# Earlier placement of the stick-breaking half of the output projection inside the attention pipeline

A Trainium2 kernel in raw Bass, reviewed for correctness before it was run.

## The reference

~~~python
import math
import jax, jax.numpy as jnp
from jax import lax
import numpy as np
D_MODEL = 1024
BATCH = 1
SEQ = 512
DEPTH = 1
HEAD_DIM = 64
FOX_HEADS = 8
SB_HEADS = 8
FOX_WIDTH = FOX_HEADS * HEAD_DIM
SB_WIDTH = SB_HEADS * HEAD_DIM
MIX_WIDTH = FOX_WIDTH + SB_WIDTH
IN_COLS = 3 * FOX_WIDTH + FOX_HEADS + 3 * SB_WIDTH
Q_BLOCK = 128
FORGET_BIAS_INIT = 3.0
N_EXPERTS = 32
TOP_K = 4
D_FF = D_MODEL
SWIGLU_LIMIT = 7.0
SWIGLU_ALPHA = 1.702
EXPERT_BLOCK = 128
NORM_EPS = 1e-5
kernel_name = "hybrid_fox_stickbreak_moe_layer"
def rmsnorm(x, g):
    xf = x.astype(jnp.float32)
    y = xf * lax.rsqrt(jnp.mean(xf * xf, axis=-1, keepdims=True) + NORM_EPS)
    return (y * g.astype(jnp.float32)).astype(x.dtype)
def to_query_blocks(t):
    b, s, h, d = t.shape
    return t.reshape(b, s // Q_BLOCK, Q_BLOCK, h, d).transpose(1, 0, 2, 3, 4)
def from_query_blocks(t):
    nb, b, qb, h, d = t.shape
    return t.transpose(1, 0, 2, 3, 4).reshape(b, nb * qb, h * d)
def forgetting_attention(q, k, v, log_f):
    b, s, h, d = q.shape
    scale = 1.0 / math.sqrt(d)
    c = jnp.cumsum(log_f.astype(jnp.float32), axis=1).transpose(0, 2, 1)
    nb = s // Q_BLOCK
    c_q = c.reshape(b, h, nb, Q_BLOCK).transpose(2, 0, 1, 3)
    kpos = jnp.arange(s)
    def block(args):
        qb, cqb, i = args
        logits = jnp.einsum('bqhd,bkhd->bhqk', qb, k).astype(jnp.float32) * scale
        logits = logits + cqb[..., None] - c[:, :, None, :]
        qpos = i * Q_BLOCK + jnp.arange(Q_BLOCK)
        causal = kpos[None, :] <= qpos[:, None]
        logits = jnp.where(causal, logits, -jnp.inf)
        p = jax.nn.softmax(logits, axis=-1).astype(v.dtype)
        return jnp.einsum('bhqk,bkhd->bqhd', p, v)
    out = lax.map(block, (to_query_blocks(q), c_q, jnp.arange(nb)))
    return from_query_blocks(out)
def stick_breaking_attention(q, k, v):
    b, s, h, d = q.shape
    scale = 1.0 / math.sqrt(d)
    nb = s // Q_BLOCK
    kpos = jnp.arange(s)
    def block(args):
        qb, i = args
        z = jnp.einsum('bqhd,bkhd->bhqk', qb, k).astype(jnp.float32) * scale
        qpos = i * Q_BLOCK + jnp.arange(Q_BLOCK)
        strict = kpos[None, :] < qpos[:, None]
        log_beta = jax.nn.log_sigmoid(z)
        log_1m = jnp.where(strict, jax.nn.log_sigmoid(-z), 0.0)
        suffix = lax.cumsum(log_1m, axis=3, reverse=True) - log_1m
        a = jnp.where(strict, jnp.exp(log_beta + suffix), 0.0).astype(v.dtype)
        return jnp.einsum('bhqk,bkhd->bqhd', a, v)
    out = lax.map(block, (to_query_blocks(q), jnp.arange(nb)))
    return from_query_blocks(out)
def moe_ffn(h, w_router, b_router, w_gate_up, b_gate_up, w_down, b_down):
    t, d = h.shape
    n_assign = t * TOP_K
    logits = (h @ w_router).astype(jnp.float32) + b_router.astype(jnp.float32)
    top_vals, top_idx = lax.top_k(logits, TOP_K)
    gates = jax.nn.softmax(top_vals, axis=-1).astype(h.dtype)
    flat_e = top_idx.reshape(-1)
    flat_tok = jnp.arange(n_assign, dtype=jnp.int32) // TOP_K
    flat_w = gates.reshape(-1)
    order = jnp.argsort(flat_e)
    sorted_e = flat_e[order]
    sorted_tok = flat_tok[order]
    sorted_w = flat_w[order]
    counts = jnp.bincount(flat_e, length=N_EXPERTS)
    starts = jnp.cumsum(counts) - counts
    padded_counts = (counts + EXPERT_BLOCK - 1) // EXPERT_BLOCK * EXPERT_BLOCK
    padded_ends = jnp.cumsum(padded_counts)
    padded_starts = padded_ends - padded_counts
    rank = jnp.arange(n_assign) - starts[sorted_e]
    dest = padded_starts[sorted_e] + rank
    n_pad = (n_assign + N_EXPERTS * (EXPERT_BLOCK - 1) + EXPERT_BLOCK - 1) // EXPERT_BLOCK * EXPERT_BLOCK
    n_blocks = n_pad // EXPERT_BLOCK
    row_tok = jnp.full((n_pad,), t, dtype=jnp.int32).at[dest].set(sorted_tok)
    row_w = jnp.zeros((n_pad,), h.dtype).at[dest].set(sorted_w)
    block_start = jnp.arange(n_blocks) * EXPERT_BLOCK
    block_e = jnp.minimum(jnp.searchsorted(padded_ends, block_start, side='right'), N_EXPERTS - 1)
    h_pad = jnp.concatenate([h, jnp.zeros((1, d), h.dtype)], axis=0)
    xs = h_pad[row_tok].reshape(n_blocks, EXPERT_BLOCK, d)
    def expert_block(args):
        xb, e = args
        gu = xb @ w_gate_up[e] + b_gate_up[e]
        gate = jnp.minimum(gu[:, 0::2], SWIGLU_LIMIT)
        up = jnp.clip(gu[:, 1::2], -SWIGLU_LIMIT, SWIGLU_LIMIT)
        act = gate * jax.nn.sigmoid(SWIGLU_ALPHA * gate) * (up + 1.0)
        return act @ w_down[e] + b_down[e]
    ys = lax.map(expert_block, (xs, block_e)).reshape(n_pad, d)
    out = jax.ops.segment_sum(ys * row_w[:, None], row_tok, num_segments=t + 1)
    return out[:t]
def setup_inputs(seed: int = 0) -> dict:
    key = jax.random.key(seed)
    ks = jax.random.split(key, 16)
    f32 = jnp.float32
    nrm = lambda k, shp, s: jax.random.normal(k, shp, f32) * s
    return {
        "x": nrm(ks[0], (BATCH, SEQ, D_MODEL), 1.0),
        "attn_norm_g": 1.0 + nrm(ks[1], (D_MODEL,), 0.02),
        "w_in": nrm(ks[2], (D_MODEL, IN_COLS), D_MODEL ** -0.5),
        "b_forget": FORGET_BIAS_INIT + nrm(ks[3], (FOX_HEADS,), 0.1),
        "fox_out_g": 1.0 + nrm(ks[4], (FOX_WIDTH,), 0.02),
        "sb_out_g": 1.0 + nrm(ks[5], (SB_WIDTH,), 0.02),
        "w_out": nrm(ks[6], (MIX_WIDTH, D_MODEL), MIX_WIDTH ** -0.5),
        "ffn_norm_g": 1.0 + nrm(ks[7], (D_MODEL,), 0.02),
        "w_router": nrm(ks[8], (D_MODEL, N_EXPERTS), D_MODEL ** -0.5),
        "b_router": nrm(ks[9], (N_EXPERTS,), 0.01),
        "w_gate_up": nrm(ks[10], (N_EXPERTS, D_MODEL, 2 * D_FF), D_MODEL ** -0.5),
        "b_gate_up": nrm(ks[11], (N_EXPERTS, 2 * D_FF), 0.01),
        "w_down": nrm(ks[12], (N_EXPERTS, D_FF, D_MODEL), D_FF ** -0.5),
        "b_down": nrm(ks[13], (N_EXPERTS, D_MODEL), 0.01),
        "final_norm_g": 1.0 + nrm(ks[14], (D_MODEL,), 0.02),
    }
def reference(x, attn_norm_g, w_in, b_forget, fox_out_g, sb_out_g, w_out, ffn_norm_g,
              w_router, b_router, w_gate_up, b_gate_up, w_down, b_down, final_norm_g):
    b, s, d = x.shape
    for _ in range(DEPTH):
        h = rmsnorm(x, attn_norm_g)
        proj = h @ w_in
        o = 0
        q_a = proj[..., o:o + FOX_WIDTH].reshape(b, s, FOX_HEADS, HEAD_DIM); o += FOX_WIDTH
        k_a = proj[..., o:o + FOX_WIDTH].reshape(b, s, FOX_HEADS, HEAD_DIM); o += FOX_WIDTH
        v_a = proj[..., o:o + FOX_WIDTH].reshape(b, s, FOX_HEADS, HEAD_DIM); o += FOX_WIDTH
        f_logit = proj[..., o:o + FOX_HEADS]; o += FOX_HEADS
        q_b = proj[..., o:o + SB_WIDTH].reshape(b, s, SB_HEADS, HEAD_DIM); o += SB_WIDTH
        k_b = proj[..., o:o + SB_WIDTH].reshape(b, s, SB_HEADS, HEAD_DIM); o += SB_WIDTH
        v_b = proj[..., o:o + SB_WIDTH].reshape(b, s, SB_HEADS, HEAD_DIM)
        log_f = jax.nn.log_sigmoid((f_logit + b_forget).astype(jnp.float32))
        y_a = rmsnorm(forgetting_attention(q_a, k_a, v_a, log_f), fox_out_g)
        y_b = rmsnorm(stick_breaking_attention(q_b, k_b, v_b), sb_out_g)
        x = x + jnp.concatenate([y_a, y_b], axis=-1) @ w_out
        h2 = rmsnorm(x, ffn_norm_g).reshape(b * s, d)
        x = x + moe_ffn(h2, w_router, b_router, w_gate_up, b_gate_up, w_down, b_down).reshape(b, s, d)
    return rmsnorm(x, final_norm_g)
_drawn_inputs = setup_inputs
def setup_inputs(seed=0):
    import zlib
    import numpy as np
    out = dict(_drawn_inputs(seed))
    spreads = {}
    factors = {'b_gate_up': 8.0, 'b_down': 8.0, 'final_norm_g': 2.881}
    for name, (base, spread) in spreads.items():
        noise = np.random.default_rng([zlib.crc32(name.encode()), seed]).standard_normal(out[name].shape)
        drawn = base * np.exp(spread * noise) if base else spread * noise
        out[name] = __import__('jax').numpy.asarray(drawn.astype(out[name].dtype))
    for name, factor in factors.items():
        out[name] = (out[name] * factor).astype(out[name].dtype)
    return out
~~~

## The kernel before

This version passed the check below.

Parts that the change does not touch are left out, as marked.

~~~python
from contextlib import ExitStack
import concourse.bass as bass
from concourse import mybir
P = 128
D = 1024
SEQ = 512
NT = SEQ // P
KD = D // P
HEADS = 8
DH = 64
GW = HEADS * DH
NE = 32
TOPK = 4
FF = 1024
BLK = 104
FEW = 64
LIMIT = 7.0
ALPHA = 1.702
EPS = 1e-5
SCALE = 1.0 / DH ** 0.5
PIECE = 4096
SLOTS = 6
MIX_SLOTS = 4
MIX_PIECES = 8
TWICE = 3
EXTRA_MAX = SEQ * TOPK // BLK
MAXBLK = -(-SEQ // BLK)
NX = EXTRA_MAX + 2 + (NE + EXTRA_MAX) % 2
NI = NE + NX
FAR = 4096.0
NEG = -1e30
ALU = mybir.AluOpType
ACT = mybir.ActivationFunctionType
AX = mybir.AxisListType
# ... lines 35 to 38 left out
def hybrid_layer(nc, x, attn_norm_g, w_in, b_forget, fox_out_g, sb_out_g, w_out, ffn_norm_g,
                 w_router, b_router, w_gate_up, b_gate_up, w_down, b_down, final_norm_g, out):
    ctx = ExitStack()
    with ctx:
        def sb(name, shape, dt=F32):
            return ctx.enter_context(nc.sbuf_tensor(name, shape, dt))
        def sem(name):
            return ctx.enter_context(nc.semaphore(name))
        h2_rows = nc.dram_tensor("h2_rows", [SEQ + P, D], F32, kind="Internal").ap()
        acc_rows = nc.dram_tensor("acc_rows", [SEQ + P, D], F32, kind="Internal").ap()
        negc_rows = nc.dram_tensor("negc_rows", [HEADS, SEQ], F32, kind="Internal").ap()
# ... lines 50 to 161 left out
        bank = [ctx.enter_context(nc.psum_tensor(f"bank{i}", [P, 512], F32)) for i in range(8)]
# ... lines 163 to 205 left out
        probT_a = sem("probT_a")
        pv_done = sem("pv_done")
        y_ready = sem("y_ready")
        scaled = sem("scaled")
        sq_ready = sem("sq_ready")
        sq_summed = sem("sq_summed")
        ssy_done = sem("ssy_done")
        rstdy = sem("rstdy")
        op_done = sem("op_done")
        x1_ready = sem("x1_ready")
        ss1 = sem("ss1")
        h2_ready = sem("h2_ready")
        h2t_done = sem("h2t_done")
        h2t_read = sem("h2t_read")
        rt_done = sem("rt_done")
        gl_ready = sem("gl_ready")
        mask_ready = sem("mask_ready")
        rank_done = sem("rank_done")
        count_ready = sem("count_ready")
        items_ready = sem("items_ready")
        sel_ready = sem("sel_ready")
        idx_done = sem("idx_done")
        idx_ready = sem("idx_ready")
        gathered = sem("gathered")
        xt_done = sem("xt_done")
        xt_ready = sem("xt_ready")
        gu_done = sem("gu_done")
        gu_used = sem("gu_used")
        g_ready = sem("g_ready")
        s_ready = sem("s_ready")
        act_ready = sem("act_ready")
        half_done = sem("half_done")
        down_done = sem("down_done")
        rows_done = sem("rows_done")
        esel_ready = sem("esel_ready")
        rows_read = sem("rows_read")
        bias_ready = sem("bias_ready")
        rel_ready = sem("rel_ready")
        u_step = sem("u_step")
        now_ready = sem("now_ready")
        pad_step = sem("pad_step")
        paused = sem("paused")
        rt_read = sem("rt_read")
        msq_ready = sem("msq_ready")
        root_ready = sem("root_ready")
        y0_ready = sem("y0_ready")
        y1_ready = sem("y1_ready")
        scattered = sem("scattered")
        fin_in = sem("fin_in")
        ssf = sem("ssf")
        fin_ready = sem("fin_ready")
        stored = sem("stored")
        OFF_F = 3 * GW
        OFF_B = OFF_F + HEADS
        mix_cols = [OFF_B, OFF_B + GW, OFF_B + 2 * GW, 0, GW, 2 * GW]
        def mix_source(n):
            if n < 6:
                return w_in[:, mix_cols[n]:mix_cols[n] + GW].rearrange("(k p) c -> p k c", p=P)
            r = GW if n == 6 else 0
            return w_out[r:r + GW, :].rearrange("(k p) c -> p k c", p=P)
        def mix_tile(n):
            return part(ring[:, n % MIX_SLOTS, :], *((KD, 512) if n < 6 else (4, D)))
        odd_buf = [rows_buf[:], cols_buf[:], xres[:].rearrange("p t d -> p (t d)")]
        def gu_tile(q, odd):
            return part(odd_buf[q] if odd and q < TWICE else ring[:, q, :], KD, 512)
        def down_tile(h):
            return part(ring[:, 4 + h, :], 4, D)
        NU = 2 * HEADS * NT
        NPAIR = HEADS
        OUT_B_STEPS = [23, 24, 25, 27, 29, 31, 33, 34]
        def tile_of(u):
            r = u % 32
            return u // 32, 2 * (r // 8) + r % 2, (r % 8) // 2
        def prob_tile(u):
            return wk[:, 4 + u % 2, :] if u < 32 else wk[:, u % 4, :]
        block = ctx.enter_context(nc.Block())
        @block.sync
        def _(sp):
            xv = x[0].rearrange("(t p) d -> p t d", p=P)
            for t in range(NT):
                sp.dma_start(xres[:, t, :], xv[:, t, :]).then_inc(x_in[t], 16)
            for n in range(MIX_PIECES):
                if n >= MIX_SLOTS:
                    sp.wait_ge(proj_done, 4 * (n - MIX_SLOTS + 1))
                sp.dma_start(mix_tile(n), mix_source(n)).then_inc(landed[n % MIX_SLOTS], 16)
            def load_piece(e, j, odd):
                which = slice(e, e + 1) if isinstance(e, int) else bass.ds(e, 1)
                if j < 4:
                    src = w_gate_up[which, :, j * 512:(j + 1) * 512]
                    dst = gu_tile(j, odd)
                else:
                    src = w_down[which, (j - 4) * 512:(j - 3) * 512, :]
                    dst = down_tile(j - 4)
                sp.dma_start(dst, src.rearrange("a (k p) c -> p (a k) c", p=P)
                             ).then_inc((landed_odd if odd and j < TWICE else landed)[j], 16)
            for j in (0, 1):
                sp.wait_ge(proj_done, 4 * (4 + j + 1))
                load_piece(0, j, False)
            sp.wait_ge(y_ready, NPAIR)
            for j in (4, 5):
                load_piece(0, j, False)
            for j in (2, 3):
                sp.wait_ge(op_done, 2 * NT * (j - 1))
                load_piece(0, j, False)
            sp.wait_ge(op_done, 4 * NT)
            load_piece(1, 0, True)
            sp.wait_ge(gathered, 16)
            sp.wait_ge(h2_out, 16 * NT)
            load_piece(1, 1, True)
            sp.wait_ge(acc_out, 16 * NT)
            sp.wait_ge(h2t_done, 2 * NT)
            sp.wait_ge(h2_ready, NT)
            load_piece(1, 2, True)
            sp.wait_ge(items_ready, 1)
            sp.wait_ge(half_ready, 1)
            n_items = sp.value_load(n_items_sb[0:1, 0:1], min_val=NE, max_val=NE + EXTRA_MAX)
            def last_pieces(e, i):
                sp.wait_ge(gu_done, i * 4)
                load_piece(e, 3, False)
                sp.wait_ge(half_done, i)
                load_piece(e, 4, False)
                sp.wait_ge(down_done, i)
                load_piece(e, 5, False)
            with sp.Fori(2, n_items) as i:
                e = sp.value_load(item_e[0:1, bass.ds(i, 1)], min_val=0, max_val=NE - 1)
                e_before = sp.value_load(item_e[0:1, bass.ds(i - 1, 1)], min_val=0, max_val=NE - 1)
                odd = sp.value_load(item_odd[0:1, bass.ds(i, 1)], min_val=0, max_val=1)
                def first_pieces(is_odd):
                    for j in range(TWICE):
                        sp.wait_ge(gu_done, i * 4 + (j - 7))
                        load_piece(e, j, is_odd)
                with sp.If(odd):
                    first_pieces(True)
                with sp.Else():
                    first_pieces(False)
                last_pieces(e_before, i - 1)
            i_last = sp.value_load(n_items_sb[0:1, 1:2], min_val=NE - 1, max_val=NE + EXTRA_MAX - 1)
            e_last = sp.value_load(item_e[0:1, bass.ds(i_last, 1)], min_val=0, max_val=NE - 1)
            last_pieces(e_last, i_last)
# ... lines 345 to 450 left out
        def _(act):
# ... lines 452 to 495 left out
            def read_proj(n):
                act.wait_ge(proj_done, n + 1)
                ps = pj_bank[n % 2]
                g, c = n // 4, n % 4
                if g in (2, 5):
                    dst = v_sb[:, c, (GW if g == 2 else 0):(GW if g == 2 else 0) + GW]
                    ins = nc.scalar.copy(dst, ps[:, :])
                else:
                    slot = {0: 0, 1: 4, 3: 8, 4: 12}[g] + c
                    if g in (0, 3):
                        ins = nc.scalar.activation(qk[:, slot, :], ps[:, :], ACT.Copy, scale=SCALE)
                    else:
                        ins = nc.scalar.copy(qk[:, slot, :], ps[:, :])
                ins.then_inc(proj_read, 1)
            def soft(u):
                g, h, t = tile_of(u)
                w = (t + 1) * P
                act.wait_ge(score_done, u + 1)
                if u == 0:
                    act.wait_ge(pads_out, 16)
                    act.wait_ge(scattered, 16)
                if u >= 2:
                    act.wait_ge(arg_ready, u - 1)
                link(nc.scalar.activation(wk[:, u % 2, 0:w], sc_bank[u % 2][:, 0:w], ACT.Abs))
                link(nc.scalar.activation(wk[:, u % 2, 0:w], wk[:, u % 2, 0:w], ACT.Exp, scale=-1.0))
                nc.scalar.activation(wk[:, u % 2, 0:w], wk[:, u % 2, 0:w], ACT.Ln, bias=1.0).then_inc(softln, 1)
            def prob(u):
                g, h, t = tile_of(u)
                w = (t + 1) * P
                act.wait_ge(arg_ready, u + 1)
                p = prob_tile(u)[:, 0:w]
                if g == 0:
                    nc.scalar.activation(p, p, ACT.Exp).then_inc(prob_ready, 1)
                else:
                    c = u - 32
                    nc.scalar.activation(p, p, ACT.Exp, scale=-1.0,
                                         bias=nmax[:, c:c + 1], accum_out=rsum[:, c:c + 1]).then_inc(prob_ready, 1)
            def copy_probT(u):
                g, h, t = tile_of(u)
                w = (t + 1) * P
                act.wait_ge(probT_done, u + 1)
                act.wait_ge(pv_done, u // 2)
                nc.scalar.copy(wk[:, 6 + u % 2, 0:w], pt_bank[u % 2][:, 0:w]).then_inc(probT_a, 1)
            def square(c):
                act.wait_ge(pv_done, 4 * (c + 1))
                if c >= 2:
                    act.wait_ge(sq_summed, c - 1)
                nc.scalar.activation(sq[:, c % 2, :], pv_bank[c % 2][:, :], ACT.Square).then_inc(sq_ready, 1)
            for n in range(8):
                read_proj(n)
            forget()
            for n in range(NU // 2 + 3):
                if 1 <= n <= 16:
                    prob(2 * n - 1)
                if n < 16:
                    read_proj(8 + n)
                    soft(2 * n)
                    soft(2 * n + 1)
                    prob(2 * n)
                if n == 1:
                    negc_copy()
                for j in (0, 1):
                    if 16 <= n < NU // 2:
                        prob(2 * n + j)
                for j in (0, 1):
                    if 32 <= 2 * n - 2 + j < NU:
                        copy_probT(2 * n - 2 + j)
                if n >= 6 and (n - 6) % 4 == 0:
                    square((n - 6) // 4)
                if n == 22:
                    root(4, 4)
            root(8, 4)
            act.wait_ge(y_ready, NPAIR)
            act.dma_start(w_r, w_router.rearrange("(k p) c -> p k c", p=P)).then_inc(r_in, 16)
            for c in range(3):
                act.dma_start(bdown_sb[c * NE:(c + 1) * NE], b_down).then_inc(bdown_in, 16)
            for t in range(NT):
                act.wait_ge(x1_ready, 2 * NT + 2 * (t + 1))
                nc.scalar.activation(h2[:, t, :], xres[:, t, :], ACT.Square,
                                     accum_out=ssq[:, 12 + t:13 + t]).then_inc(ss1, 1)
                root(12 + t, 1)
                act.wait_ge(h2_ready, t + 1)
                act.dma_start(h2_rows[t * P:(t + 1) * P, :], h2[:, t, :]).then_inc(h2_out, 16)
            def gate_exp(t):
                act.wait_ge(gl_ready, t + 1)
                nc.scalar.activation(gexp[:, t, :], gexp[:, t, :], ACT.Exp).then_inc(y0_ready, 1)
            for t in range(NT):
                gate_exp(t)
            act.wait_ge(gathered, 16)
            for t in range(NT):
                act.dma_start(acc_rows[t * P:(t + 1) * P, :], xres[:, t, :]).then_inc(acc_out, 16)
            act.wait_ge(count_ready, 1)
            n_items = act.value_load(n_items_sb[0:1, 0:1], min_val=NE, max_val=NE + EXTRA_MAX)
            with act.Fori(0, n_items) as i:
                few = act.value_load(item_few[0:1, bass.ds(i, 1)], min_val=0, max_val=1)
                before_i = act.value_load(few_before[0:1, bass.ds(i, 1)], min_val=0, max_val=NE)
                def sigmoid(q):
                    act.wait_ge(g_ready, i * 4 + (q + 1))
                    nc.scalar.activation(stile[q % 2], gtile[q % 2], ACT.Sigmoid, scale=ALPHA).then_inc(s_ready, 1)
                with act.If(few):
                    for p in range(2):
                        act.wait_ge(rows_done, before_i * 2 + (p + 1))
                        nc.scalar.copy(gu_rows[:, p, :], pt_bank[p][:, :]).then_inc(rows_read, 1)
                        sigmoid(2 * p)
                        sigmoid(2 * p + 1)
                with act.Else():
                    for q in range(4):
                        sigmoid(q)
                act.wait_ge(down_done, i + 1)
                act.wait_ge(idx_ready, i + 3)
                act.wait_ge(scattered, i * 16 + 16)
                nc.scalar.activation(ysb[:, 0:512], pv_bank[0][0:BLK, :], ACT.Copy, scale=gate_now[:, 0:1]
                                     ).then_inc(y0_ready, 1)
            nc.scalar.preload_act_table_set("natural_log_exp_and_others")
            act.dma_start(fing, final_norm_g.rearrange("(a d) -> a d", a=1).to_broadcast([P, D])).then_inc(fing_in, 16)
            act.wait_ge(scattered, n_items * 16 + 16)
            for t in range(NT):
                act.dma_start(xres[:, t, :], acc_rows[t * P:(t + 1) * P, :]).then_inc(x_in[t], 16)
            for t in range(NT):
                act.wait_ge(x_in[t], 32)
                nc.scalar.activation(rows[:, t, :], xres[:, t, :], ACT.Square, accum_out=ssq[:, t:t + 1]).then_inc(ssf, 1)
                root(t, 1)
        @block.vector
        def _(dve):
            chain = [0]
            def link(ins):
                chain[0] += 1
                ins.then_inc(dstep, 1)
                dve.wait_ge(dstep, chain[0])
            rms_count = [0]
            def rms(col, n, width, src=None):
                c = slice(col, col + n)
                nc.vector.tensor_scalar(msq[:, c], ssq[:, c] if src is None else src, 1.0 / width, EPS, ALU.mult, ALU.add).then_inc(msq_ready, 1)
                rms_count[0] += 1
                dve.wait_ge(root_ready, rms_count[0])
                link(nc.vector.reciprocal(rstd[:, c], rstd[:, c]))
            for t in range(NT):
                dve.wait_ge(ssx, t + 1)
                rms(t, 1, D)
# ... lines 635 to 658 left out
                w = (t + 1) * P
                if g == 0:
                    dve.wait_ge(softln, u + 1)
                    z = sc_bank[u % 2][:, 0:w]
                    link(nc.vector.scalar_tensor_tensor(out=wk[:, 2, 0:w], in0=z, scalar=0.0, in1=wk[:, u % 2, 0:w],
                                                        op0=ALU.max, op1=ALU.add))
                    link(nc.vector.tensor_tensor_scan(out=wk[:, 3, w - 1::-1], data0=onesrow[:, 0:1].to_broadcast([P, w]),
                                                      data1=wk[:, 2, w - 1::-1], initial=0.0,
                                                      op0=ALU.mult, op1=ALU.add))
                    if u >= 2:
                        dve.wait_ge(probT_done, u - 1)
                    nc.vector.tensor_tensor(wk[:, 4 + u % 2, 0:w], z, wk[:, 3, 0:w], ALU.subtract).then_inc(arg_ready, 1)
                else:
                    c = u - 32
                    dve.wait_ge(score_done, u + 1)
                    if c == 0:
                        dve.wait_ge(negc_in, 16)
                    if c >= 4:
                        dve.wait_ge(probT_done, u - 3)
                    nc.vector.tensor_tensor_reduce(out=prob_tile(u)[:, 0:w], in0=sc_bank[u % 2][:, 0:w],
                                                   in1=negc[:, h, 0:w], scale=-1.0, scalar=3e38, op0=ALU.add,
                                                   op1=ALU.min, accum_out=nmax[:, c:c + 1]).then_inc(arg_ready, 1)
            def copy_probT(u):
                g, h, t = tile_of(u)
                w = (t + 1) * P
                dve.wait_ge(probT_done, u + 1)
                if u >= 2:
                    dve.wait_ge(pv_done, u // 2)
                nc.vector.tensor_copy(wk[:, 6 + u % 2, 0:w], pt_bank[u % 2][:, 0:w]).then_inc(probT_v, 1)
            def scale_prob(u):
                g, h, t = tile_of(u)
                c, w = u - 32, (t + 1) * P
                dve.wait_ge(prob_ready, u + 1)
                link(nc.vector.reciprocal(rinv[:, c:c + 1], rsum[:, c:c + 1]))
                nc.vector.tensor_scalar(prob_tile(u)[:, 0:w], prob_tile(u)[:, 0:w], rinv[:, c:c + 1], None, ALU.mult
                                        ).then_inc(scaled, 1)
            def read_y(c):
                dve.wait_ge(sq_ready, c + 1)
                k = (4 if c < 4 else 0) + c % 4
                nc.vector.tensor_scalar(yT[:, k, :], pv_bank[c % 2][:, :], g_mix[:, k:k + 1], None, ALU.mult
                                        ).then_inc(y_ready, 1)
            def norm_y(g):
                dve.wait_ge(ssy_done, g + 1)
                rms(4 + 4 * g, 4, GW, ssq_bank[g][:, 0:8].rearrange("p (t a) -> p t a", a=2)[:, :, 0])
            def read_op(m):
                g, t, half = m // 8, (m % 8) // 2, m % 2
                dve.wait_ge(op_done, m + 1)
                c = slice(half * 512, half * 512 + 512)
                nc.vector.scalar_tensor_tensor(out=xres[:, t, c], in0=pj_bank[m % 2][:, :],
                                               scalar=rstd[:, 4 + 4 * g + t:5 + 4 * g + t], in1=xres[:, t, c],
                                               op0=ALU.mult, op1=ALU.add).then_inc(x1_ready, 1)
            dve.wait_ge(tr_done, KD)
            for n in range(NU // 2 + 3):
                if n == 0:
                    read_bgu()
                    forget_z()
                for u in (2 * n - 2, 2 * n - 1):
                    if 32 <= u < NU:
                        scale_prob(u)
                for u in (2 * n, 2 * n + 1):
                    if u < NU:
                        arg(u)
                if n == 0:
                    forget_sum()
                for u in (2 * n - 2, 2 * n - 1):
                    if 0 <= u < 32:
                        copy_probT(u)
                if n >= 6 and (n - 6) % 4 == 0:
                    read_y((n - 6) // 4)
                if n == 22:
                    norm_y(0)
                if n - 1 in OUT_B_STEPS:
                    read_op(OUT_B_STEPS.index(n - 1))
            read_op(7)
            norm_y(1)
            def norm_1(t):
                dve.wait_ge(ss1, t + 1)
                rms(12 + t, 1, D)
                nc.vector.tensor_scalar(h2[:, t, :], xres[:, t, :], rstd[:, 12 + t:13 + t], None, ALU.mult
                                        ).then_inc(h2_ready, 1)
            def read_h2t(t):
                for hf in range(2):
                    dve.wait_ge(h2t_done, 2 * t + hf + 1)
                    nc.vector.tensor_tensor(h2T[:, 4 * hf:4 * hf + 4, t * P:(t + 1) * P],
                                            pt_bank[hf][:, :].rearrange("p (k c) -> p k c", c=P),
                                            g_ffn[:, 4 * hf:4 * hf + 4].rearrange("p (k a) -> p k a", a=1)
                                            .to_broadcast([P, 4, P]), ALU.mult).then_inc(h2t_read, 1)
            def route(ts):
                a, b = ts[0], ts[-1] + 1
                n = b - a
                dve.wait_ge(r_in, 32)
                for t in ts:
                    dve.wait_ge(rt_done, t + 1)
                    nc.vector.scalar_tensor_tensor(out=logits[:, t, :], in0=logit_bank[t][:, 0:NE],
                                                   scalar=rstd[:, 12 + t:13 + t], in1=br_b[:], op0=ALU.mult, op1=ALU.add
                                                   ).then_inc(rt_read, 1)
                for t in ts:
                    dve.wait_ge(rt_read, t + 1)
                    ins = nc.vector.max(top8[:, t, :], logits[:, t, :])
                link(ins)
                for t in ts:
                    ins = nc.vector.max_index(topi[:, t, :], top8[:, t, :], logits[:, t, :])
                link(ins)
                for t in ts:
                    nc.vector.tensor_scalar(gexp[:, t, :], top8[:, t, 0:TOPK], top8[:, t, 0:1], None, ALU.subtract
                                            ).then_inc(gl_ready, 1)
                link(nc.vector.tensor_copy(topk_places[:, a * TOPK:b * TOPK].rearrange("p (t k) -> p t k", k=TOPK),
                                           topi[:, a:b, 0:TOPK]))
                oh = onehot[:, a:b].rearrange("p t k e -> p (t k) e")
                link(nc.vector.tensor_tensor(
                    oh, iota[:, 0:NE].rearrange("p (b e) -> p b e", b=1).to_broadcast([P, n * TOPK, NE]),
                    topk_places[:, a * TOPK:b * TOPK].rearrange("p (k a) -> p k a", a=1).to_broadcast([P, n * TOPK, NE]),
                    ALU.is_equal))
                link(nc.vector.tensor_reduce(maskf[:, a:b, :], onehot[:, a:b].rearrange("p t k e -> p t e k"), AX.X,
                                             ALU.add))
                nc.vector.tensor_copy(maskb[:, a:b, :], maskf[:, a:b, :]).then_inc(mask_ready, n)
            def gates():
                dve.wait_ge(y0_ready, NT)
                link(nc.vector.tensor_reduce(gsum[:], gexp[:], AX.X, ALU.add))
                link(nc.vector.reciprocal(ginv[:], gsum[:]))
                link(nc.vector.tensor_tensor(gexp[:], gexp[:],
                                             ginv[:].rearrange("p (t a) -> p t a", a=1).to_broadcast([P, NT, TOPK]),
                                             ALU.mult))
                link(nc.vector.tensor_tensor(onehot_g.rearrange("p t k e -> p (t k) e"),
                                             onehot.rearrange("p t k e -> p (t k) e"),
                                             gexp[:].rearrange("p t (k a) -> p (t k) a", a=1)
                                             .to_broadcast([P, NT * TOPK, NE]), ALU.mult))
                link(nc.vector.tensor_reduce(gate_et[:].rearrange("p (e t) -> p t e", t=NT),
                                             onehot_g.rearrange("p t k e -> p t e k"), AX.X, ALU.add))
            for t in range(NT):
                read_op(8 + 2 * t)
                read_op(9 + 2 * t)
                if t >= 1:
                    read_h2t(t - 1)
                norm_1(t)
            read_h2t(NT - 1)
            route((0, 1))
            route((2, 3))
            dve.wait_ge(rank_done, 1)
# ... lines 798 to 936 left out
        def _(pe):
# ... lines 938 to 999 left out
                g, h, t = tile_of(u)
                if g == 0:
                    pe.wait_ge(prob_ready, u + 1)
                else:
                    pe.wait_ge(scaled, u - 31)
                if u >= 2:
                    if u - 2 < 32:
                        pe.wait_ge(probT_v, u - 1)
                    else:
                        pe.wait_ge(probT_a, u - 33)
                for s in range(t + 1):
                    last = nc.tensor.transpose(pt_bank[u % 2][:, s * P:(s + 1) * P],
                                               prob_tile(u)[:, s * P:(s + 1) * P], ident[:])
                last.then_inc(probT_done, 1)
            def attend(n):
                g, _, t = tile_of(2 * n)
                c = n // NT
                if g == 0:
                    pe.wait_ge(probT_v, 2 * n + 2)
                else:
                    pe.wait_ge(probT_a, 2 * n - 30)
                if t == 0 and c >= 2:
                    pe.wait_ge(y_ready, c - 1)
                pe.wait_ge(proj_read, 8 + t + 1 if g == 0 else 20 + t + 1)
                for s in range(t + 1):
                    for j in (0, 1):
                        o = (GW if g == 0 else 0) + tile_of(2 * n + j)[1] * DH
                        last = nc.tensor.matmul(pv_bank[c % 2][j * DH:(j + 1) * DH, t * P:(t + 1) * P],
                                                v_sb[:, s, o:o + DH], wk[:, 6 + j, s * P:(s + 1) * P],
                                                start=(s == 0), stop=(s == t))
                last.then_inc(pv_done, 1)
            def sum_squares(g):
                pe.wait_ge(sq_summed, 4 * (g + 1))
                for t in range(NT):
                    last = nc.tensor.matmul(ssq_bank[g][:, 2 * t:2 * t + 2], sqsum[:, t * P:(t + 1) * P], onescol[:],
                                            start=True, stop=True)
                last.then_inc(ssy_done, 1)
            def project_out(m):
                g, t, half = m // 8, (m % 8) // 2, m % 2
                if m % 8 == 0:
                    n = 6 + g
                    pe.wait_ge(landed[n % MIX_SLOTS], 16 * (n // MIX_SLOTS + 1))
                    pe.wait_ge(y_ready, 4 * (g + 1))
                    if g == 0:
                        pe.wait_ge(msq_ready, 5)
                if m >= 2:
                    pe.wait_ge(x1_ready, m - 1)
                w = mix_tile(6 + g)
                for k in range(4):
                    last = nc.tensor.matmul(pj_bank[m % 2][:, :], yT[:, (4 if g == 0 else 0) + k, t * P:(t + 1) * P],
                                            w[:, k, half * 512:half * 512 + 512], start=(k == 0), stop=(k == 3))
                last.then_inc(op_done, 1)
            for n in range(8):
                project(n)
            transpose_bgu()
            forget_logits()
            for n in range(NU // 2 + 3):
                if n < 16:
                    project(8 + n)
                if n < NU // 2:
                    scores(n)
                if 0 <= n - 2 < NU // 2:
                    attend(n - 2)
                for u in (2 * n - 2, 2 * n - 1):
                    if 0 <= u < NU:
                        if u == 0:
                            pe.wait_ge(bgu_read, 1)
                            pe.wait_ge(zf_ready, 1)
                        transpose_prob(u)
                if n == 21:
                    sum_squares(0)
                if n in OUT_B_STEPS:
                    project_out(OUT_B_STEPS.index(n))
            def transpose_h2(t):
                pe.wait_ge(x1_ready, 8 + 2 * (t + 1))
                for hf in range(2):
                    if t >= 1:
                        pe.wait_ge(h2t_read, 2 * t - 1 + hf)
                    for k in range(4):
                        kk = 4 * hf + k
                        last = nc.tensor.transpose(pt_bank[hf][:, k * P:(k + 1) * P], xres[:, t, kk * P:(kk + 1) * P],
                                                   ident[:])
                    last.then_inc(h2t_done, 1)
            def router(t):
                pe.wait_ge(h2t_read, 2 * t + 2)
                pe.wait_ge(r_in, 32)
                for k in range(KD):
                    last = nc.tensor.matmul(logit_bank[t][:, 0:NE], h2T[:, k, t * P:(t + 1) * P], w_r[:, k, :],
                                            start=(k == 0), stop=(k == KD - 1))
                last.then_inc(rt_done, 1)
            for t in range(NT):
                project_out(8 + 2 * t)
                project_out(9 + 2 * t)
                if t == 0:
                    sum_squares(1)
                if t > 0:
                    transpose_h2(t - 1)
                if t > 1:
                    router(t - 2)
            transpose_h2(NT - 1)
            router(NT - 2)
            router(NT - 1)
            pe.wait_ge(mask_ready, NT)
            pe.wait_ge(x1_ready, 4 * NT)
            for t in range(NT + 1):
                top = min(t, NT - 1)
                for s in range(top + 1):
                    last = nc.tensor.matmul(pj_bank[0][:, t * NE:(t + 1) * NE], (before if s == t else ones)[:],
                                            maskb[:, s, :], start=(s == 0), stop=(s == top))
            last.then_inc(rank_done, 1)
            def slot_rows():
                for t in range(NT):
                    last = nc.tensor.matmul(pj_bank[0][0:BLK, 0:6], sel[:, t, :], info[:, t, :],
                                            start=(t == 0), stop=(t == NT - 1))
                last.then_inc(idx_done, 1)
            def transpose_x():
                for k in range(KD):
                    hf, kk = k // 4, k % 4
                    last = nc.tensor.transpose(pt_bank[hf][:, kk * BLK:(kk + 1) * BLK], xg[:, k * P:(k + 1) * P],
                                               ident[0:BLK, 0:BLK])
                last.then_inc(xt_done, 1)
            pe.wait_ge(sel_ready, 1)
            slot_rows()
            pe.wait_ge(gu_used, 2)
            pe.wait_ge(idx_ready, 1)
            slot_rows()
            pe.wait_ge(gathered, 16)
            transpose_x()
            pe.wait_ge(sel_ready, 2)
            slot_rows()
            pe.wait_ge(count_ready, 1)
            pe.wait_ge(bdown_ready, 1)
            pe.wait_ge(half_ready, 1)
            n_items = pe.value_load(n_items_sb[0:1, 0:1], min_val=NE, max_val=NE + EXTRA_MAX)
            with pe.Fori(0, n_items) as i:
                pe.wait_ge(xt_ready, i + 1)
                few = pe.value_load(item_few[0:1, bass.ds(i, 1)], min_val=0, max_val=1)
                odd = pe.value_load(item_odd[0:1, bass.ds(i, 1)], min_val=0, max_val=1)
                half_i = pe.value_load(item_half[0:1, bass.ds(i, 1)], min_val=0, max_val=NI // 2)
# ... lines 1139 to 1239 left out
_INS = ["x", "attn_norm_g", "w_in", "b_forget", "fox_out_g", "sb_out_g", "w_out", "ffn_norm_g", "w_router", "b_router",
        "w_gate_up", "b_gate_up", "w_down", "b_down", "final_norm_g"]
def kernel(**inputs):
# ... lines 1243 to 1248 left out
    for name in _INS:
        a = _np.ascontiguousarray(inputs[name])
        arrays[f"in_{name}_dram"] = a
        args.append(nc.dram_tensor(f"in_{name}_dram", a.shape, _mybir.dt.from_np(a.dtype), kind="ExternalInput").ap())
    args.append(nc.dram_tensor("out_0_dram", (1, SEQ, D), _mybir.dt.float32, kind="ExternalOutput").ap())
# ... lines 1254 to 1257 left out
~~~

## The change

The eight output-projection steps of the stick-breaking group are spread over the forgetting-attention steps so that the tensor engine has fill-in work. The change starts them as soon as the group's last head pair is normalisable. `sum_squares(0)` moves to step 19, `norm_y(0)` and `root(4, 4)` move to step 20, and `OUT_B_STEPS` begins at step 20 and ends at step 33. The first half of the projection should then be off the critical path by the time attention finishes.

~~~diff
--- before.py
+++ after.py
@@ -271,9 +271,9 @@
         def down_tile(h):
             return part(ring[:, 4 + h, :], 4, D)
         NU = 2 * HEADS * NT
         NPAIR = HEADS
-        OUT_B_STEPS = [23, 24, 25, 27, 29, 31, 33, 34]
+        OUT_B_STEPS = [20, 21, 22, 24, 26, 28, 30, 33]
         def tile_of(u):
             r = u % 32
             return u // 32, 2 * (r // 8) + r % 2, (r % 8) // 2
         def prob_tile(u):
@@ -561,9 +561,9 @@
                     if 32 <= 2 * n - 2 + j < NU:
                         copy_probT(2 * n - 2 + j)
                 if n >= 6 and (n - 6) % 4 == 0:
                     square((n - 6) // 4)
-                if n == 22:
+                if n == 20:
                     root(4, 4)
             root(8, 4)
             act.wait_ge(y_ready, NPAIR)
             act.dma_start(w_r, w_router.rearrange("(k p) c -> p k c", p=P)).then_inc(r_in, 16)
@@ -724,9 +724,9 @@
                     if 0 <= u < 32:
                         copy_probT(u)
                 if n >= 6 and (n - 6) % 4 == 0:
                     read_y((n - 6) // 4)
-                if n == 22:
+                if n == 20:
                     norm_y(0)
                 if n - 1 in OUT_B_STEPS:
                     read_op(OUT_B_STEPS.index(n - 1))
             read_op(7)
@@ -1065,9 +1065,9 @@
                         if u == 0:
                             pe.wait_ge(bgu_read, 1)
                             pe.wait_ge(zf_ready, 1)
                         transpose_prob(u)
-                if n == 21:
+                if n == 19:
                     sum_squares(0)
                 if n in OUT_B_STEPS:
                     project_out(OUT_B_STEPS.index(n))
             def transpose_h2(t):
~~~

## The check

The check is the build for the chip, then a run in the instruction-level simulator with its race detector on. The run must end, and the outputs must be finite and agree with the reference within bounds. The ways it can end:

A. it passes
B. a data race: two accesses to the same memory (SBUF, PSUM or DRAM) that nothing orders, a PSUM bank conflict among them
C. a semaphore race: a wait that different increments can meet, or an increment or clear that is not ordered with a wait and can change what the wait sees
D. deadlock or hang: instructions wait on each other for ever, whether the build finds the cycle, the simulator stops, or the run times out
E. NaN or inf turns up in an output or on the way
F. wrong values: finite, but they differ from the reference by more than the check allows
G. a read of memory that was never written or still holds another tile's data, or an access out of bounds
H. the build refuses the kernel: no space, an operand or instruction that the hardware rules do not allow, or a check of the builder such as low-precision accumulation
I. the chip stops the program with an error

## The review, before the run

Sizes: `NU = 64`, so every engine's loop is `range(35)`, n = 0..34.

**Start of the moved work**
- `square(3)` is at ACT step 18 and needs `pv_done` 16, from `attend(15)` at PE step 17. PE step 19 can therefore wait for `sq_summed` 4. The summing code is not shown, but it needs only `square(3)`.
- `project_out(0)` waits for `msq_ready` 5, so `ssq_bank[0]` very likely shares a projection bank. The last read of those banks is `read_proj(23)` at ACT step 15. `attend(17)` has seen only `proj_read` 22, but the PE's `scaled` and `sq_summed` waits pass through ACT step 18, which is later. Safe.
- DVE step 20 issues `scale_prob(38, 39)` and `arg(40, 41)` before `norm_y(0)`. ACT step 20 needs only those and PE step 20's transposes before `root(4, 4)`. PE's `project_out(0)` comes after those transposes. No cycle.
- `y_ready` 4 comes from `read_y(3)` at DVE step 18. `landed[2]` reaches 32 after `proj_done` 12. The order of the `root` and `rms` calls is unchanged, so their counts match. Safe.

**Middle of the schedule**
PE issues m = 0..7 at steps 20, 21, 22, 24, 26, 28, 30, 33. DVE reads one step later: 21, 22, 23, 25, 27, 29, 31, 34. `pe.wait_ge(x1_ready, m - 1)` is always met by a strictly earlier DVE step, for example m = 7 at step 33 needs `read_op(5)` from step 29. No deadlock.

**End of the schedule: the least trusted place**
The DVE loop runs `if n - 1 in OUT_B_STEPS: read_op(...)`. The old last entry was 34, so its read would have fallen at n = 35, outside the loop. The unconditional `read_op(7)` after the loop supplied it.

The new last entry is 33, so n = 34 is inside the loop and issues `read_op(7)`. The trailing `read_op(7)` remains, so it runs twice, back to back. Consequences:

1. The second call reads `in1=xres[:, 3, 512:1024]`, which the first call has just written. Only `dve.wait_ge(op_done, 8)` stands between them, and it is already satisfied. Every other dependent DVE pair here uses `link` or a semaphore round trip. The Trainium skill's VectorE page says the pipeline drain does not make a same-engine read-after-write safe.

2. `project_out(9)` overwrites `pj_bank[1]` after `x1_ready` 8, which the first `read_op(7)` supplies. The second `read_op(7)` still reads `pj_bank[1]`, and nothing orders it against those matmuls. This is also a same-bank access by two engines, which the skill's PSUM page describes as a collision.

3. `x1_ready` is one too high from here on. It reaches 9 with the duplicate and 10 with `read_op(8)`. ACT's `act.wait_ge(x1_ready, 2 * NT + 2 * (t + 1))` is 10 for t = 0, so its Square reads all of `xres[:, 0, :]` while `read_op(9)` still updates columns 512..1023. `transpose_h2(0)` waits for the same 10 and has the same fault. The Square of each later tile repeats it.

4. From m = 9 on, `project_out(m)` waits for `x1_ready` m − 1, which `read_op(m - 3)` now supplies. The two-bank rotation is one read short.

Values would also be wrong. Rows 384..511, columns 512..1023 get the stick-breaking term twice. That term has a standard deviation near 0.7 (512 products with unit-RMS inputs and weight variance 1/1024). The comparison comes only at the end of the run, and the unordered accesses come long before it.

There is no hang: the extra increment only lets waits through earlier, and `x1_ready` 16 is still reached. Reads are of written memory, and no shapes or allocations changed, so the build has nothing new to refuse.

A semaphore race is unlikely, since all `x1_ready` increments come from DVE in program order.

Chances: A 2%, B 85%, C 2%, D 2%, E 1%, F 7%, G 0.5%, H 0.5%, I 0%.

Forecast: B

## The result

The version failed with a data race.

~~~text
RaceCondition: Single-core race (core 0)
READ(xres) without proper synchronization with prior op WRITE(xres) which is DVE instruction #294, but this READ is only synchronized with DVE instructions through #292.
Prior Instruction I-1856 : DVE TensorScalarPtr wait:S[op_done]>=8 out=[dt.float32@xres_set+3584:[[4096, 128], [1, 512]]] in=[dt.float32@bank7_set:[[512, 128], [1, 512]], dt.float32@rstd_set+7:[[16, 128], [1, 1]], dt.float32@xres_set+3584:[[4096, 128], [1, 512]]] op0=AluOpType.mult reverse0=False op1=AluOpType.add reverse1=False apply_transpose=False is_tensor_scalar_addr=False is_scalar_tensor_tensor=True is_tensor_tensor_scan=False negate_second_output=False  update:S[x1_ready]++1
Current Instruction I-1858 : DVE TensorScalarPtr wait:S[op_done]>=8 out=[dt.float32@xres_set+3584:[[4096, 128], [1, 512]]] in=[dt.float32@bank7_set:[[512, 128], [1, 512]], dt.float32@rstd_set+7:[[16, 128], [1, 1]], dt.float32@xres_set+3584:[[4096, 128], [1, 512]]] op0=AluOpType.mult reverse0=False op1=AluOpType.add reverse1=False apply_transpose=False is_tensor_scalar_addr=False is_scalar_tensor_tensor=True is_tensor_tensor_scan=False negate_second_output=False  update:S[x1_ready]++1
~~~

## The repair

A later version passed the same check. Against the failing version:

~~~diff
--- before.py
+++ after.py
@@ -723,19 +723,18 @@
                 for u in (2 * n - 2, 2 * n - 1):
                     if 0 <= u < 32:
                         copy_probT(u)
                 if n >= 6 and (n - 6) % 4 == 0:
                     read_y((n - 6) // 4)
                 if n == 20:
                     norm_y(0)
                 if n - 1 in OUT_B_STEPS:
                     read_op(OUT_B_STEPS.index(n - 1))
-            read_op(7)
             norm_y(1)
             def norm_1(t):
                 dve.wait_ge(ss1, t + 1)
                 rms(12 + t, 1, D)
                 nc.vector.tensor_scalar(h2[:, t, :], xres[:, t, :], rstd[:, 12 + t:13 + t], None, ALU.mult
                                         ).then_inc(h2_ready, 1)
             def read_h2t(t):
                 for hf in range(2):
                     dve.wait_ge(h2t_done, 2 * t + hf + 1)
~~~

## Why

**The lines that cause it.** The DVE loop is `for n in range(NU // 2 + 3)` with `NU = 64`, so n runs from 0 to 34. Inside it stands `if n - 1 in OUT_B_STEPS: read_op(OUT_B_STEPS.index(n - 1))`, so DVE reads each projection step one trip after PE issues it.

The old list ended in 34. Its read would have fallen at n = 35, which does not exist, and the `read_op(7)` after the loop did that work. The new list ends in 33, so trip n = 34 already calls `read_op(7)`. The call after the loop stayed, and it ran a second time.

**How the message comes about.** The tool prints two identical instructions, I-1856 and I-1858.
- Both wait `S[op_done]>=8`, which is `op_done, m + 1` for m = 7.
- Both use `rstd_set+7`, which is `4 + 4 * g + t` with g = 0 and t = 3.
- Both write `xres_set+3584`, which is 3 × 1024 + 512: tile 3, second half.

These are the two calls of `read_op(7)`.

The first writes those 512 columns of `xres`. The second reads them as `in1`. Between the two stands only the wait for `op_done` 8, a PE count that the first call had already found met. That count was raised before the first call ran, so it cannot say that the first call's write has finished.

The tool says the second call is synchronised with DVE only through #292, while the write is #294. If DVE's instructions are numbered one by one, this fits. After `scale_prob(63)` at n = 32, DVE issues `read_y(7)` and then `read_op(7)`, both at n = 34. PE's transposes wait for `scale_prob(63)` through `scaled`, and `project_out(7)` follows them on PE. The numbering itself is not shown.

**What else the second call would have done.** The run stopped at this race, so the following is not run.
- The group's term would be added twice to rows 384..511, columns 512..1023, wherever the second call reads what the first call wrote.
- `project_out(9)` could overwrite `pj_bank[1]` under the second read, since it waits only for `x1_ready` 8, which the first call supplies.
- `x1_ready` would be one too high from there on. The wait for 10 before the Square and the transposes of tile 0 would then be met by `read_op(8)` instead of `read_op(9)`.

**The repair.** Its one deleted line is the `read_op(7)` after the loop. With it gone, the loop calls m = 0..7 once each, at n = 21, 22, 23, 25, 27, 29, 31 and 34, and `x1_ready` leaves the loop at 8. That removes the reported pair. It also removes the double addition and the surplus increment, so it cures the cause and does not merely quiet the check.

The moves of `sum_squares(0)`, `norm_y(0)` and `root(4, 4)`, and the new `OUT_B_STEPS` itself, are unchanged in the version that passed. The three moves have nothing to do with the failure. The new list matters only through its last entry, 33, which made the line after the loop a duplicate.

Adding a wait for the first call's `x1_ready` increment between the two calls would silence this message but leave the term added twice (not run).

## On a chip

The result would very likely be wrong on a chip too: by the code, the second `read_op(7)` adds the same term to `xres` again wherever it reads what the first call wrote. An element of `xres` that it read stale could come out with the term only once, so the stored values depend on the timing. The Trainium skill's VectorE page also says the drain does not make a same-engine read-after-write safe, and its PSUM page makes PE writing `pj_bank[1]` during the second read a possible bank collision. Nothing shown measures stale data for this exact pair of 512-column instructions.

## The review in hindsight

The forecast was right, and its first listed consequence is the pair the tool reported, in the same place: `xres[:, 3, 512:1024]`. The deciding step was to carry the last list entry through the one-trip lag: 34 would have been read at n = 35, outside `range(35)`, while 33 is read at n = 34, inside it. That turned the untouched line after the loop into a duplicate. The second useful step was to see that the wait for `op_done` 8 was already met, and so ordered nothing between the two calls.

One later detail is off. The review says that "From m = 9 on" the wait of `project_out(m)` is supplied by `read_op(m - 3)`. By count, m = 9 waits for 8, which the first `read_op(7)` gives. m = 10 waits for 9, which the duplicate gives. Only from m = 11 does `read_op(m - 3)` supply the value. This does not touch the forecast.

## What to carry to other kernels

When a schedule list is moved and a consumer follows it with a lag, count the last entry plus the lag against the loop's bound, and look for a hand-written tail call that covered the entry falling outside. Count the calls per index: each must run exactly once, above all where the call adds in place and raises a semaphore. A wait that an earlier instruction has already passed orders nothing between that instruction and the next, and by the Trainium skill's VectorE page program order on VectorE alone does not make a read of fresh data safe.
